# A change to a kernel

A Trainium2 kernel in Tile for eight cores. Each change is traced through the code before it is run; then its result is given, and at the end why.

## The inputs

From the reference program:

~~~python
D_MODEL = 1024
BATCH = 1
SEQ = 512
DEPTH = 1
GRID_W = 64
CTX_LEN = 256
HEAD_DIM = 64
A_HEADS = 4
A_KV_HEADS = 2
A_WIDTH = A_HEADS * HEAD_DIM
A_KV_WIDTH = A_KV_HEADS * HEAD_DIM
HY_WIDTH = 256
HY_ORDER = 2
HY_IN = (HY_ORDER + 1) * HY_WIDTH
HY_BANDS = 16
HY_EMB_DIM = 1 + 2 * HY_BANDS
HY_HIDDEN = 64
HY_FILTER_CH = 2 * HY_ORDER * HY_WIDTH
HY_FAST_DECAY = 0.3
HY_SLOW_DECAY = 1.5
HY_TARGET = 1e-2
D_HEADS = 4
D_VALUE_DIM = 2 * HEAD_DIM
D_WIDTH = D_HEADS * D_VALUE_DIM
D_QK_WIDTH = D_HEADS * 2 * HEAD_DIM
MIX_WIDTH = A_WIDTH + HY_WIDTH + D_WIDTH
IN_SPLITS = (A_WIDTH, A_WIDTH + A_KV_WIDTH, A_WIDTH + 2 * A_KV_WIDTH, A_WIDTH + 2 * A_KV_WIDTH + HY_IN, A_WIDTH + 2 * A_KV_WIDTH + HY_IN + D_QK_WIDTH, A_WIDTH + 2 * A_KV_WIDTH + HY_IN + 2 * D_QK_WIDTH)
IN_WIDTH = A_WIDTH + 2 * A_KV_WIDTH + HY_IN + 2 * D_QK_WIDTH + D_WIDTH
D_FF = 2816
ROPE_THETA = 10000.0
Q_BLOCK = 128
EPS = 1e-6
kernel_name = 'hybrid_parallel_heads_flow_block'
~~~

The reference program's inputs, by name, type and shape, before any split over the cores:

~~~text
x: bfloat16 [1, 512, 1024]
c: bfloat16 [1, 1024]
ctx: bfloat16 [1, 256, 1024]
c_ctx: bfloat16 [1024]
norm1_g: bfloat16 [1, 1024]
norm2_g: bfloat16 [1, 1024]
w_mod: bfloat16 [1, 1024, 6144]
b_mod: bfloat16 [1, 6144]
w_in: bfloat16 [1, 1024, 2816]
qn_a: bfloat16 [1, 64]
kn_a: bfloat16 [1, 64]
qn_d: bfloat16 [1, 64]
kn_d: bfloat16 [1, 64]
lam_q1: bfloat16 [1, 64]
lam_k1: bfloat16 [1, 64]
lam_q2: bfloat16 [1, 64]
lam_k2: bfloat16 [1, 64]
hy_conv_w: bfloat16 [1, 3, 768]
hy_conv_b: bfloat16 [1, 768]
hy_fw1: bfloat16 [1, 33, 64]
hy_fb1: bfloat16 [1, 64]
hy_fw2: bfloat16 [1, 64, 64]
hy_fb2: bfloat16 [1, 64]
hy_fw3: bfloat16 [1, 64, 1024]
hy_fb3: bfloat16 [1, 1024]
hy_freq: bfloat16 [1, 64]
hy_bias: bfloat16 [1, 2, 256]
g_out: bfloat16 [1, 1024]
w_out: bfloat16 [1, 1024, 1024]
w_up: bfloat16 [1, 1024, 5632]
ffn_conv_w: bfloat16 [1, 3, 2816]
ffn_conv_b: bfloat16 [1, 2816]
w_down: bfloat16 [1, 2816, 1024]
~~~

## The kernel

This version passes the check below. Parts that the changes do not touch are left out, as marked.

~~~python
import math
import ml_dtypes
import numpy as np
import concourse.bass as bass
from concourse import mybir
F32 = mybir.dt.float32
F32R = mybir.dt.float32r
BF16 = mybir.dt.bfloat16
ACT = mybir.ActivationFunctionType
ALU = mybir.AluOpType
AX = mybir.AxisListType
EPS = 1e-6
GROUPS = [list(range(8))]
ALL = ("core_a", "core_b", "hbm")
def input_shard_spec():
    return {
        "x": (None, ALL, None),
        "ctx": (None, ALL, None),
        "norm2_g": (None, ALL),
        "hy_bias": (None, None, ALL),
        "w_out": (None, None, ALL),
        "ffn_conv_w": (None, None, ALL),
        "ffn_conv_b": (None, ALL),
        "w_down": (None, ALL, None),
    }
def _tables():
# ... lines 27 to 46 left out
    decay = np.exp(-tt[:, None] * np.abs(dl)[None]).astype(np.float32)
    ident = np.eye(128, dtype=np.float32)
    L = np.zeros((128, 128), np.float32)
    for i in range(64):
# ... lines 51 to 59 left out
    cst = np.concatenate([L, bo, msk.reshape(128, 384)], 1).astype(ml_dtypes.bfloat16)
    return rope, dft, rot, z, decay, cst, ident.astype(ml_dtypes.bfloat16)
def kernel(tc, ins, outs):
    nc = tc.nc
# ... lines 64 to 75 left out
    V, S, G, T, Q = nc.vector, nc.scalar, nc.gpsimd, nc.tensor, nc.sync
# ... lines 77 to 82 left out
    ):
        REG = {}
        top = [0]
        def tl(name, shape, dt=F32, on=None, at=0):
            size = int(np.prod(shape[1:])) * (2 if dt == BF16 else 4)
            size = (size + 31) // 32 * 32
            if on is None:
                off = top[0]
                top[0] += size
                REG[name] = (off, size)
            else:
                off = REG[on][0] + at
                assert at + size <= REG[on][1], (name, on, at, size, REG[on])
                REG[name] = (off, size)
            return sb.tile(shape, dt, name=name, offset=off)
        def tmp(tag, shape, dt=F32, bufs=None):
            nb = {"f512": 4, "k0": 2, "sq": 2, "rk": 1, "jk": 1}.get(tag, bufs)
            return wk.tile(shape, dt, name=tag, tag=tag, **({"bufs": nb} if nb else {}))
        def psw(shape=(128, 1024), dt=F32):
            return pw.tile(list(shape), dt, name="w", tag="w")
        def psb(shape=(128, 512), dt=F32):
            return pb.tile(list(shape), dt, name="b", tag="b")
        def mm(o, l, r, st=True, sp=True):
            T.matmul(o, l, r, start=st, stop=sp)
        xt = tl("xt", [96, 1024], BF16)
        Q.dma_start(out=xt[0:64, :], in_=ins["x"][0])
        G.dma_start(out=xt[64:96, :], in_=ins["ctx"][0])
        v1 = tl("v1", [72, 128], BF16)
        S.dma_start(out=v1[0:8, :], in_=ins["c"][0].rearrange("(k p) -> k p", p=128))
        S.dma_start(out=v1[8:16, :], in_=ins["c_ctx"][:].rearrange("(k p) -> k p", p=128))
        ident_t = tl("ident_t", [128, 128], BF16)
        Q.dma_start(out=ident_t[:], in_=id_d[:, :])
        ident = ident_t[:]
        S.dma_start(out=v1[16:24, :], in_=ins["norm1_g"][0].rearrange("(k p) -> k p", p=128))
        S.dma_start(out=v1[24:72, :], in_=ins["b_mod"][0].rearrange("(k p) -> k p", p=128))
# ... lines 118 to 122 left out
        wi = tl("wi", [128, 8, 672], BF16)
        def lw(c0, n, off):
            Q.dma_start(out=wi[:, :, c0:c0 + n], in_=win[:, bass.ds(off, n)].rearrange("(k p) n -> p k n", p=128))
        v4 = tl("v4", [3, 64], BF16)
        G.dma_start(out=v4[0:1, :], in_=ins["hy_fb1"][:, :])
        G.dma_start(out=v4[1:2, :], in_=ins["hy_fb2"][:, :])
        G.dma_start(out=v4[2:3, :], in_=ins["hy_freq"][:, :])
        fw1b = tl("fw1b", [33, 64], BF16)
        G.dma_start(out=fw1b[:], in_=ins["hy_fw1"][0])
        zt = tl("zt", [128, 512], F32)
        G.dma_start(out=zt[0:33, :], in_=z_d[:, :])
        fw2b = tl("fw2b", [64, 64], BF16)
        G.dma_start(out=fw2b[:], in_=ins["hy_fw2"][0])
        v2 = tl("v2", [20, 128], BF16)
        G.dma_start(out=v2[0:1, :].rearrange("p (a n) -> p a n", a=2), in_=ins["kn_d"][:, :].unsqueeze(1).to_broadcast([1, 2, 64]))
        G.dma_start(out=v2[1:2, 0:64], in_=ins["qn_a"][:, :])
        G.dma_start(out=v2[1:2, 64:128], in_=ins["kn_a"][:, :])
        G.dma_start(out=v2[2:3, :].rearrange("p (a n) -> p a n", a=2), in_=ins["qn_d"][:, :].unsqueeze(1).to_broadcast([1, 2, 64]))
        lw(352, 128, head * 128 + 1792)
        lw(288, 64, kvh * 64 + 256)
# ... lines 143 to 166 left out
        identf = tl("identf", [128, 128], F32)
        V.tensor_copy(identf[:], ident)
        identf = identf[:]
        h1 = tl("h1", [128, 512])
# ... lines 171 to 176 left out
        def vec_t(src, r, w, name):
            p = psb([128, 128], BF16)
            T.transpose(p[0:w, 0:r], src, ident[0:r, 0:r])
            o = tl(name, [w, r], F32)
            V.tensor_copy(o[:], p[0:w, 0:r])
            return o
        jk = tl("jk0", [96, 1024], BF16)
        ssx = tl("ssx", [96, 1])
        sg = tl("sg", [128, 16])
        pxt = psb([128, 8, 96], BF16)
        for k in range(8):
            T.transpose(pxt[:, k, :], xt[:, k * 128:(k + 1) * 128], ident[0:96, 0:96])
        v1T = vec_t(v1[:], 72, 128, "v1T")
        S.activation(jk[:], xt[:], ACT.Square, accum_out=ssx[:])
# ... lines 191 to 210 left out
        V.tensor_reduce(mAv, pA[:].rearrange("p b (v h) -> p b v h", v=2), axis=AX.X, op=ALU.add)
        V.tensor_tensor(mAv, mAv, v1T[:, bass.ds(pid * 2 + 24, 2)].unsqueeze(2).to_broadcast([128, 2, 2]), op=ALU.add)
        EA = tl("EA", [128, 8, 6])
        XL = tl("XL", [128, 8, 512], BF16)
        XX = tl("XX", [128, 8, 256], BF16)
# ... lines 216 to 252 left out
        hbias = tl("hbias", [128, 2, 32], BF16)
        Q.dma_start(out=hbias[:], in_=ins["hy_bias"][0:1].to_broadcast([128, 2, 32]))
        Q.dma_start(out=cst[:, 256:640], in_=cst_d[:, 256:640])
        lamv = tl("lamv", [128, 4, 64], BF16)
        for j, n in enumerate(("lam_q1", "lam_k1", "lam_q2", "lam_k2")):
            Q.dma_start(out=lamv[:, j, :], in_=ins[n][0:1, :].to_broadcast([128, 64]))
        v5 = tl("v5", [8, 128], BF16)
        for h in range(2):
# ... lines 261 to 271 left out
        for j in range(4):
            Q.dma_start(out=wmB[:, :, j, :], in_=wmod[:, bass.ds(pid * 128 + (2048 + 1024 * j), 128)].rearrange("(k p) n -> p k n", p=128))
        wup = tl("wup", [128, 8, 704], BF16)
        for j in range(2):
            Q.dma_start(out=wup[:, :, j * 352:(j + 1) * 352], in_=ins["w_up"][0][:, bass.ds(pid * 352 + 2816 * j, 352)].rearrange("(k p) n -> p k n", p=128))
        fw1f = tl("fw1f", [33, 64])
        V.tensor_copy(fw1f[:], fw1b[:])
# ... lines 279 to 283 left out
        def sine(dst, ps, bias):
            u = tmp("f512", [128, 512])
            u = u[0:64]
            V.tensor_scalar(u[:], ps, bias, frq[:], op0=ALU.add, op1=ALU.mult)
            n = tmp("f512", [128, 512])
            n = n[0:64]
            V.tensor_scalar(n[:], u[:], 12582912.0, None, op0=ALU.add)
            V.tensor_scalar(n[:], n[:], 12582912.0, None, op0=ALU.subtract)
            V.tensor_tensor(u[:], u[:], n[:], op=ALU.subtract)
            S.activation(dst, u[:], ACT.Sin, scale=6.2831850)
# ... lines 294 to 301 left out
        def table(name, src):
            o = tl(name, [128, 512])
            ov = o[:].rearrange("p (r c) -> p r c", r=8)
            G.tensor_tensor(ov, src[:, 0:8].unsqueeze(2).to_broadcast([128, 8, 64]), src[:, 8:72].unsqueeze(1).to_broadcast([128, 8, 64]), op=ALU.add)
            return o
        sint = table("sint", rt[:, 1, :])
        for j in range(3):
# ... lines 309 to 313 left out
        am = tl("am", [128, 8, 2])
        ng1 = v1T[:, 16:24].rearrange("p (r b) -> p r b", b=2).unsqueeze(3).to_broadcast([128, 4, 2, 2])
        V.scalar_tensor_tensor(am[:].rearrange("p (r b) v -> p r b v", b=2), scv, 1.0, ng1, op0=ALU.add, op1=ALU.mult)
        sh4 = tl("sh4", [128, 8, 2, 2], BF16)
# ... lines 318 to 320 left out
        WH = tl("WH", [128, 8, 672], BF16)
        WL = tl("WL", [128, 8, 384], BF16)
        CH = tl("CH", [128, 8, 448], BF16)
        CL = tl("CL", [128, 8, 256], BF16)
# ... lines 325 to 327 left out
        for k in range(8):
            w = wi[:, k, 224:480]
            S.activation(WH[:, k, 224:480], w, ACT.Copy, scale=am[:, k, 0:1])
            S.activation(CH[:, k, 0:256], w, ACT.Copy, scale=am[:, k, 1:2])
            V.scalar_tensor_tensor(WL[:, k, 128:384], w, am[:, k, 0:1], WH[:, k, 224:480], op0=ALU.mult, op1=ALU.subtract)
            V.scalar_tensor_tensor(CL[:, k, :], w, am[:, k, 1:2], CH[:, k, 0:256], op0=ALU.mult, op1=ALU.subtract)
# ... lines 334 to 339 left out
        def diag(j):
            G.tensor_tensor(rdg[:, j], identf[0:96, 0:96].unsqueeze(1).to_broadcast([96, 8, 96]), EA[0:96, :, 4 + j:5 + j].to_broadcast([96, 8, 96]), op=ALU.mult)
        diag(1)
        diag(0)
# ... lines 344 to 351 left out
        b2T, qT, kT = tl("b2T", [128, 768], F32R), tl("qT", [128, 256], F32R), tl("kT", [128, 768], F32R)
        def proj(p, c0, n, lat, ctx, ks, last=None):
            for k in ks:
                mm(p[:, 0:n], WH[:, k, c0:c0 + 128], lat(k), k == 0, False)
                mm(p[:, 0:n], WL[:, k, c0 - 96:c0 + 32], lat(k), False, False)
                if ctx:
                    mm(p[:, 512:768], CH[:, k, c0 - 224:c0 - 96], ctx(k), k == 0, False)
                    mm(p[:, 512:768], CL[:, k, c0 - 224:c0 - 96], ctx(k), False, False)
            if last is not None:
                mm(p[:, 0:n], brow[:, c0:c0 + 128], last, False, True)
                if ctx:
                    mm(p[:, 512:768], brow[:, c0:c0 + 128], ri[:, 512:768], False, True)
        def unmix(dst, p, m, copy):
            pv = p[0:m].rearrange("p (b q) t -> p b q t", b=2)
            for d0, d1, t0, t1 in ((0, 512, 0, 64), (512, 768, 64, 96)):
                copy(dst[:, d0:d1].rearrange("p (b q t) -> p b q t", b=2, q=4), pv[:, :, :, t0:t1])
        def bias_rows(c0, n):
            p = psb()
            for k in range(8):
                mm(p[0:4, 0:n], sh4[:, k].rearrange("p v h -> p (v h)"), wi[:, k, c0:c0 + n], k == 0, k == 7)
            V.tensor_copy(brow[:, c0:c0 + n], p[0:4, 0:n])
        def evac(p, n):
            k0 = tmp("k0", [128, 768], F32R)
            V.tensor_copy(k0[:, 0:n], p[:, 0:n])
            sq = tmp("sq", [128, 768], F32R)
            S.activation(sq[:, 0:n], p[:, 0:n], ACT.Square)
            return k0, sq
        def norm_pe(j, k0, sq, n, nl, rel, rec):
            psx = psb()
            mm(psx[:, 0:nl], Lg[j][:], k0[:, 0:nl])
            pss = psw()
            mm(pss[:, 0:nl], bones[:], sq[:, 0:nl], True, False)
            mm(pss[:, 0:nl], onesr[0:4, :], rel, False, True)
            if n > nl:
                mm(pss[:, nl:n], bones[:], sq[:, nl:n], True, False)
                mm(pss[:, nl:n], onesr[0:4, :], rec, False, True)
            return psx, pss
        def norm_ew(j, k0, psx, pss, n, nl, gc, sn, dst):
            k0f = k0[:].bitcast(F32)
# ... lines 391 to 402 left out
        def unmix(dst, p, b, m, copy):
            for d0, t0, nt in ((0, 0, 64), (512, 64, 32)):
                copy(dst[:, d0 + 4 * nt * b:d0 + 4 * nt * (b + 1)].rearrange("p (q t) -> p q t", q=4), p[0:m, :, t0:t0 + nt])
        p0, p1 = psw(), psw()
        proj(p0, 352, 512, lat, ctx, range(0, 8))
        for b in range(2):
# ... lines 409 to 417 left out
        for k in range(8):
            S.activation(WH[:, k, 480:672], wi[:, k, 480:672], ACT.Copy, scale=am[:, k, 0:1])
        proj(p1, 224, 512, lat, ctx, range(2, 4))
        p_mlp2 = psb()
# ... lines 422 to 436 left out
        hf = tl("hf", [128, 4, 4, 32], on="xt")
        V.tensor_tensor(hf[:], pf[:].rearrange("p t (g c) -> p t g c", g=4), dec[:].unsqueeze(2).to_broadcast([128, 4, 4, 32]), op=ALU.mult)
        ha = tl("ha", [128, 512], F32R, on="wmA", at=0)
        S.activation(ha[:], hf[:].rearrange("p t g c -> p (t g c)"), ACT.Abs)
        bias_rows(0, 224)
        pq = psb()
        def own(ap):
            return ap.rearrange("p (t c) -> p t c", t=2)[:, :, bass.ds(half * 128, 128)]
        qlat = lambda k: XL[:].rearrange("p r (t k) -> p (r t) k", k=8).rearrange("p (t c) k -> p t c k", t=2)[:, :, bass.ds(half * 128, 128), k]
        proj(pq, 96, 256, qlat, None, range(0, 8), own(ri[:, 0:512]))
# ... lines 447 to 462 left out
        rotn = tl("rotn", [128, 2, 4, 64], on="h1")
        G.tensor_tensor(rotn[:], rot[:].unsqueeze(3).to_broadcast([128, 2, 4, 64]), hn[:].unsqueeze(1).unsqueeze(1).to_broadcast([128, 2, 4, 64]), op=ALU.mult)
        for b in range(2):
            pr = psb([128, 4, 96])
            mm(pr[:], onesr[0:96, :], rdg[:, 0, 4 * b:4 * b + 4, :].rearrange("p r t -> p (r t)"))
            unmix(rb, pr, b, 128, lambda o, i: S.activation(o, i, ACT.Copy))
        for k in range(8):
            S.activation(CH[:, k, 256:448], wi[:, k, 480:672], ACT.Copy, scale=am[:, k, 1:2])
        bias_rows(480, 192)
        wdn = tl("wdn", [128, 3, 1024], BF16, on="rdg")
        Q.dma_start(out=wdn[:, 0:2, :], in_=ins["w_down"][0, 0:256, :].rearrange("(k p) n -> p k n", p=128))
        Q.dma_start(out=wdn[0:96, 2, :], in_=ins["w_down"][0, 256:352, :])
        vt = tl("vt", [128, 6, 192], BF16)
        def vproj(i):
            p = psb()
            for k in range(8):
                mm(p[:, 0:192], xl[:, i * 128:(i + 1) * 128, k] if i < 4 else xx[:, i * 128 - 512:i * 128 - 384, k], WH[:, k, 480:672] if i < 4 else CH[:, k, 256:448], k == 0, False)
            mm(p[:, 0:192], ri[:, i * 128:(i + 1) * 128], brow[:, 480:672], False, True)
            S.activation(vt[:, i, :], p[:, 0:192], ACT.Copy, scale=r6[:, i:i + 1])
        vproj(0)
        n2 = norm_pe(2, *e2, 256, 256, own(re[:, 0:512]), None)
# ... lines 484 to 489 left out
        G.tensor_scalar(hb5[:], hbias[:].rearrange("p a b -> p (a b)"), 1.0 / 512, None, op0=ALU.mult)
        kc = []
        for a in range(2):
            p = psb([128, 4, 128])
            for f in range(4):
                for k in range(4):
                    mm(p[:, f, :], dft[:, k, a, f * 128:(f + 1) * 128], hpm[:, k, :, :].rearrange("p a b -> p (a b)"), k == 0, k == 3)
            kc.append(p)
        Kr = tl("Kr", [128, 4, 64])
        Ki = tl("Ki", [128, 4, 64])
        ka = tl("ka", [128, 4, 64], on="h2f", at=0)
        kb = tl("kb", [128, 4, 64], on="h2f", at=1024)
        V.tensor_tensor(Kr[:], kc[0][:, :, 0:64], rotn[:, 0], op=ALU.mult)
        V.tensor_tensor(Ki[:], kc[0][:, :, 64:128], rotn[:, 1], op=ALU.mult)
        V.tensor_tensor(ka[:], kc[1][:, :, 0:64], rotn[:, 1], op=ALU.mult)
        V.tensor_tensor(kb[:], kc[1][:, :, 64:128], rotn[:, 0], op=ALU.mult)
        G.tensor_tensor(Kr[:], Kr[:], ka[:], op=ALU.add)
        G.tensor_tensor(Kr[:], Kr[:], hb5[:].unsqueeze(1).to_broadcast([128, 4, 64]), op=ALU.add)
        G.tensor_tensor(Ki[:], Ki[:], kb[:], op=ALU.subtract)
        def scores(q, k):
            p = psw()
            mm(p[:, 0:512], q, k[:, 0:512])
            mm(p[:, 512:768], q, k[:, 512:768])
            ng = tmp("ng", [128, 1], bufs=4)
            V.tensor_reduce(ng[:], p[:, 0:768], axis=AX.X, op=ALU.max, negate=True)
            pr = tmp("pr", [128, 768], BF16)
            rsum = tmp("rsum", [128, 1], bufs=4)
            S.activation(pr[:], p[:, 0:768], ACT.Exp, bias=ng[:], accum_out=rsum[:])
            return pr, rsum
        def probs_t(pr):
            pt = psb([128, 6, 128], BF16)
            for i in range(6):
                T.transpose(pt[:, i, :], pr[:, i * 128:(i + 1) * 128], ident)
            ptb = tmp("ptb", [128, 6, 128], BF16)
            V.tensor_copy(ptb[:, 0:3], pt[:, 0:3])
            S.activation(ptb[:, 3:6], pt[:, 3:6], ACT.Copy)
            return ptb
        def values(ptb, rsum, vcols, nv):
            po = psb()
            for i in range(6):
                mm(po[:, 0:nv], ptb[:, i, :], vt[:, i, vcols:vcols + nv], i == 0, i == 5)
            rc = tmp("rc", [128, 1], bufs=4)
            V.reciprocal(rc[:], rsum[:])
            return po, rc
        yd = tl("yd", [128, 2, 128], BF16)
        ya = tl("ya", [128, 2, 64], BF16)
        ssd = tl("ssd", [128, 2])
        sx = tl("sx", [128, 7])
        zz = tl("zz", [128, 4, 32], BF16)
        yh = tl("yh", [128, 4, 32])
        def out_a(t, po, rc):
            oa = tmp("oa", [128, 64])
            V.tensor_scalar(oa[:], po[:, 0:64], rc[:], None, op0=ALU.mult)
            jk = tmp("jka", [128, 64])
            S.activation(jk[:], oa[:], ACT.Square, accum_out=sx[:, t:t + 1])
            G.tensor_copy(ya[:, t, :], oa[:])
        def out_d0(po0, rc0):
            od = tmp("od", [128, 128])
            V.tensor_scalar(od[:], po0[:, 0:128], rc0[:], None, op0=ALU.mult)
            return od
        def out_d1(t, od, po1, rc1):
            c1 = tmp("c1", [128, 1])
            V.tensor_tensor(c1[:], rc1[:], nlam[:], op=ALU.mult)
            V.scalar_tensor_tensor(od[:], po1[:, 0:128], c1[:], od[:], op0=ALU.mult, op1=ALU.add)
            jk = tmp("jkd", [128, 128])
            S.activation(jk[:], od[:], ACT.Square, accum_out=ssd[:, t:t + 1])
            rd = tmp("rd", [128, 1])
            S.activation(rd[:], ssd[:, t:t + 1], ACT.Ln, scale=1.0 / 128, bias=epst[:])
            S.activation(rd[:], rd[:], ACT.Exp, scale=-0.5)
            return lambda: V.tensor_scalar(yd[:, t, :], od[:], rd[:], None, op0=ALU.mult)
        def conv_in(o, src):
            p = psb([128, 2, 4, 32])
            for a in range(2):
                for f in range(4):
                    for k in range(4):
                        mm(p[:, a, f, :], dft[:, k, a, f * 128:(f + 1) * 128], src[:, k, :], k == 0, k == 3)
            k0, k1 = o * 32, (o + 1) * 32
            y1 = tmp("y1", [128, 2, 4, 32])
            V.tensor_tensor(y1[:], p[:], Kr[:, :, k0:k1].unsqueeze(1).to_broadcast([128, 2, 4, 32]), op=ALU.mult)
            y2 = tmp("y2", [128, 2, 4, 32])
            V.tensor_tensor(y2[:], p[:], Ki[:, :, k0:k1].unsqueeze(1).to_broadcast([128, 2, 4, 32]), op=ALU.mult)
            y = tmp("yy", [128, 2, 4, 32], BF16)
            V.tensor_tensor(y[:, 0], y1[:, 0], y2[:, 1], op=ALU.add)
            V.tensor_tensor(y[:, 1], y1[:, 1], y2[:, 0], op=ALU.subtract)
            return y
        def conv_out(y, gate, dst):
            q = psb([128, 4, 32])
            for t in range(4):
                for a in range(2):
                    for f in range(4):
                        mm(q[:, t, :], dft[:, f, a, t * 128:(t + 1) * 128], y[:, a, f, :], a == 0 and f == 0, a == 1 and f == 3)
            V.tensor_tensor(dst, q[:], gate, op=ALU.mult)
        tq = lambda t: slice(t * 128, (t + 1) * 128)
        unit_a = lambda t: scores(qaT[64:128, tq(t)], b2T[64:128, :])
        unit_d = lambda t, c: scores(qT[64 * c:64 * c + 64, tq(t)], kT[64 * c:64 * c + 64, :])
        a0 = unit_a(0)
        v3T = vec_t(v3[:], 8, 96, "v3T")
        ph = psb()
        for k in range(8):
            mm(ph[0:96, :], WH[:, k, 0:96], lat(k), k == 0, False)
        mm(ph[0:96, :], brow[:, 0:96], ri[:, 0:512], False, True)
        a1 = unit_a(1)
        V.tensor_tensor(u0[:, 1:513], ph[0:96, :], rb[0:96, 0:512], op=ALU.mult)
        u1 = tl("u1", [96, 512], on="zt")
        S.activation(u1[:], u0[:, 1:513], ACT.Identity, scale=v3T[:, 1:2], bias=v3T[:, 3:4])
        ta0 = probs_t(a0[0])
        d00 = unit_d(0, 0)
        V.scalar_tensor_tensor(u1[:], u0[:, 0:512], v3T[:, 0:1], u1[:], op0=ALU.mult, op1=ALU.add)
        ub = tl("ub", [96, 512], BF16, on="wmA", at=3072)
        V.scalar_tensor_tensor(ub[:], u0[:, 2:514], v3T[:, 2:3], u1[:], op0=ALU.mult, op1=ALU.add)
        pa0 = values(ta0, a0[1], 0, 64)
        ta1 = probs_t(a1[0])
        d01 = unit_d(0, 1)
        out_a(0, *pa0)
        put = psb([128, 4, 96], BF16)
        for i in range(4):
            T.transpose(put[:, i, :], ub[:, i * 128:(i + 1) * 128], ident[0:96, 0:96])
        ut = tl("ut", [128, 4, 96], BF16)
        V.tensor_copy(ut[:], put[:])
        pa1 = values(ta1, a1[1], 0, 64)
        y0 = conv_in(0, ut[:, :, 0:32])
        out_a(1, *pa1)
        lq = tl("lq", [128, 2, 64])
        lv = lamv[:].rearrange("p (a b) n -> p a b n", a=2)
        G.tensor_tensor(lq[:], lv[:, :, 0, :], lv[:, :, 1, :], op=ALU.mult)
        ls = tl("ls", [128, 2])
        V.tensor_reduce(ls[:], lq[:], axis=AX.X, op=ALU.add)
        le = tl("le", [128, 2])
        S.activation(le[:], ls[:], ACT.Exp)
        nlam = tl("nlam", [128, 1])
        V.tensor_tensor(nlam[:], le[:, 1:2], le[:, 0:1], op=ALU.subtract)
        V.tensor_scalar(nlam[:], nlam[:], -0.2, None, op0=ALU.add)
        td0 = probs_t(d00[0])
        d10 = unit_d(1, 0)
        conv_out(y0, ut[:, :, 32:64], zz[:])
        pd0 = values(td0, d00[1], 64, 128)
        v2T = vec_t(v2[:], 20, 128, "v2T")
        v5T = vec_t(v5[:], 8, 128, "v5T")
        V.tensor_scalar(v2T[:, 16:20], v2T[:, 16:20], 0.8, None, op0=ALU.mult)
        G.tensor_tensor(woD[:], woD[:], v2T[:, 16:20].unsqueeze(2).to_broadcast([128, 4, 128]), op=ALU.mult)
        for h in range(2):
            G.tensor_tensor(woX[:, h], woX[:, h], v5T[:].unsqueeze(2).to_broadcast([128, 8, 128]), op=ALU.mult)
        wsum = tl("wsum", [128, 3])
        V.tensor_tensor(wsum[:, 0:2], v2T[:, 4:6], v2T[:, 6:8], op=ALU.add)
        V.tensor_tensor(wsum[:, 0:2], wsum[:, 0:2], v2T[:, 8:10], op=ALU.add)
        V.tensor_tensor(wsum[0:96, 2:3], v3T[:, 4:5], v3T[:, 5:6], op=ALU.add)
        V.tensor_tensor(wsum[0:96, 2:3], wsum[0:96, 2:3], v3T[:, 6:7], op=ALU.add)
        pB = psb([128, 4, 2])
        for j in range(4):
            for k in range(8):
                mm(pB[:, j, :], wmB[:, k, j, :], s4[:, k, 0:2], k == 0, k == 7)
        mB = tl("mB", [128, 4])
        V.tensor_reduce(mB[:], pB[:], axis=AX.X, op=ALU.add)
        V.tensor_tensor(mB[:], mB[:], v1T[:, 40:72].rearrange("p (j r) -> p j r", r=8)[:, :, bass.ds(pid, 1)].rearrange("p j o -> p (j o)"), op=ALU.add)
        y1c = conv_in(1, zz[:])
        od0 = out_d0(*pd0)
        td1 = probs_t(d01[0])
        d11 = unit_d(1, 1)
        conv_out(y1c, ut[:, :, 64:96], yh[:])
        pd1 = values(td1, d01[1], 64, 128)
        yhb = tl("yhb", [128, 4, 32], BF16)
        V.tensor_copy(yhb[:], yh[:])
        yh2 = tl("yh2", [128, 4, 32])
        V.tensor_tensor(yh2[:], yh[:], yh[:], op=ALU.mult)
        V.tensor_reduce(sx[:, 2:6], yh2[:], axis=AX.X, op=ALU.add)
        V.tensor_copy(sx[:, 6:7], mB[:, 1:2])
        EX = tl("EX", [128, 8, 7])
        EYX = tl("EYX", [128, 8, 256], BF16, on="wi", at=0)
        EYD = [tl("EYD%d" % t, [128, 8, 128], BF16, on="wi", at=4096 + 2048 * t) for t in range(2)]
        ES = [tl("ES%d" % t, [128, 8, 2]) for t in range(2)]
        EH = [tl("EH%d" % t, [128, 8, 256], BF16, on="WH", at=4096 * t) for t in range(2)]
        ED = [tl("ED0", [128, 8, 256], BF16, on="wmB", at=0), tl("ED1", [128, 8, 257], BF16, on="dft", at=0)]
        EO = [tl("EO0", [128, 2, 8, 128], BF16, on="XX", at=0), tl("EO1", [128, 2, 8, 128], BF16, on="wmB", at=4096)]
        EL = tl("EL", [1, 8, 128], BF16)
        yX = tl("yX", [128, 256], BF16)
        yD = tl("yD", [128, 256], BF16)
        pY = psb([128, 256], BF16)
        for t in range(2):
            T.transpose(pY[0:64, t * 128:(t + 1) * 128], ya[:, t, :], ident)
        for i in range(4):
            r0 = 64 + 32 * (i % 2)
            c0 = 128 * (i // 2)
            T.transpose(pY[r0:r0 + 32, c0:c0 + 128], yhb[:, i, :], ident, tile_position=(0, r0))
        S.activation(yX[:], pY[:], ACT.Copy)
        with tc.collective(replica_groups=GROUPS, shared_outs=[EX[:], EYX[:], EL[:]] + [e[:] for p in (EYD, ES, EH, ED, EO) for e in p], sems=13) as cc:
            sems = list(cc.sems)
            def gather(dst, src, pat="R p f -> S p R f", how="repeat"):
                s = sems.pop()
                inc = cc.remote_dma_broadcast_einops(dst, src, remote_sem=s, **{how: pat})
                cc.wait_inc(s, inc, acquire=[dst])
            def send_d(t):
                p = psb([128, 128], BF16)
                T.transpose(p[:], yd[:, t, :], ident)
                V.tensor_copy(yD[:, t * 128:(t + 1) * 128], p[:])
                gather(EYD[t][:], yD[:, t * 128:(t + 1) * 128])
            gather(EX[:], sx[:])
            gather(EYX[:], yX[:])
            r8 = tl("r8", [128, 2, 4])
            YX = [tl("YX%d" % t, [128, 8, 128], BF16, on="CH", at=3072 + 2048 * t) for t in range(2)]
            def scales():
                V.tensor_reduce(r8[:, :, 0:2], EX[:, :, 0:2].rearrange("p (a h) j -> p j h a", h=2), axis=AX.X, op=ALU.add)
                V.tensor_reduce(r8[:, :, 2:4], EX[:, :, 2:6].rearrange("p r (j g) -> p j g r", j=2), axis=AX.X, op=ALU.add)
                S.activation(r8[:], r8[:], ACT.Ln, scale=1.0 / 256, bias=epst[:])
                S.activation(r8[:], r8[:], ACT.Exp, scale=-0.5)
            def diag8(t):
                d8 = tl("d8%d" % t, [128, 4, 128], BF16, on="CH", at=1024 * t)
                V.tensor_tensor(d8[:], ident.unsqueeze(1).to_broadcast([128, 4, 128]), r8[:, t, :].unsqueeze(2).to_broadcast([128, 4, 128]), op=ALU.mult)
                return d8
            def rows8(t, d8):
                p = psb()
                for h in range(2):
                    o = p[:, h * 128:(h + 1) * 128]
                    mm(o, masks[:, 0, :], d8[:, h, :], True, False)
                    mm(o, masks[:, 1, :], d8[:, 2, :], False, False)
                    mm(o, masks[:, 2, :], d8[:, 3, :], False, True)
                MB = tl("MB%d" % t, [128, 256], BF16, on="CH", at=2048 + 512 * t)
                S.activation(MB[:], p[:, 0:256], ACT.Copy)
                return MB
            def scaled(t, MB):
                EYv = EYX[:].rearrange("p (a h) (t f) -> p a h t f", h=2, t=2)[:, :, :, t, :]
                Yv = YX[t][:].rearrange("p (a h) f -> p a h f", h=2)
                for a in range(4):
                    V.tensor_tensor(Yv[:, a], EYv[:, a], MB[:].rearrange("p (h f) -> p h f", h=2), op=ALU.mult)
            a2 = tl("a2", [128, 1])
            g2d = tl("g2d", [128, 128], BF16)
            identr = tl("identr", [128, 128], F32R)
            x1T = tl("x1T", [128, 512], F32R, on="CL", at=0)
            sq2 = tl("sq2", [128, 512], F32R, on="CL", at=2048)
            xg = tl("xg", [128, 512], BF16, on="WL", at=0)
            r2 = tl("r2", [128, 2, 2])
            d4 = tl("d4", [128, 4, 128], F32R, on="wmA", at=0)
            r2b = tl("r2b", [128, 512], on="wi", at=8192)
            def mix(t):
                px = psw([128, 2, 512])
                for r in range(8):
                    for g in range(2):
                        mm(px[:, g, 0:128], woX[:, g, r, :], YX[t][:, r, :], r == 0, False)
                for g in range(2):
                    for d in range(4):
                        mm(px[:, g, 0:128], woD[:, d, :], EYD[t][:, 2 * d + g, :], False, d == 3)
                return px
            def stream(t, px):
                c = slice(256 * t, 256 * t + 256)
                V.scalar_tensor_tensor(x1T[:, c].rearrange("p (g r q) -> p g r q", g=2, r=2), px[:, :, 0:128].rearrange("p g (r q) -> p g r q", r=2), mB[:, 0:1], xl[:, c, bass.ds(pid, 1)].rearrange("p (g r q) o -> p g r (q o)", g=2, r=2), op0=ALU.mult, op1=ALU.add)
                x1f = x1T[:, c].bitcast(F32)
                V.tensor_scalar(xg[:, c], x1f, a2[:], None, op0=ALU.mult)
                S.activation(sq2[:, c], x1f, ACT.Square)
                gather(EH[t][:], xg[:, c])
            def squares(t):
                p2 = psb([128, 2, 2])
                for i in range(2):
                    mm(p2[:, i, :], sq2[:, 256 * t + i * 128:256 * t + (i + 1) * 128], onesr[:, 0:2])
                s2t = tmp("s2t", [128, 2])
                V.tensor_copy(s2t[:], p2[:, :, 0])
                gather(ES[t][:], s2t[:])
            def token_scale(t):
                V.tensor_reduce(r2[:, t, :], ES[t][:].rearrange("p r j -> p j r"), axis=AX.X, op=ALU.add)
                S.activation(r2[:, t, :], r2[:, t, :], ACT.Ln, scale=1.0 / 1024, bias=epst[:])
                S.activation(r2[:, t, :], r2[:, t, :], ACT.Exp, scale=-0.5)
                for i in range(2):
                    V.tensor_scalar(d4[:, 2 * t + i, :], identf, r2[:, t, i:i + 1], None, op0=ALU.mult)
            def token_rows(t):
                p = psb()
                for i in range(2):
                    mm(p[:, i * 128:(i + 1) * 128], onesr[:], d4[:, 2 * t + i, :])
                S.activation(r2b[:, 256 * t:256 * t + 256], p[:, 0:256], ACT.Copy)
            blk = [(0, 128), (128, 128), (256, 96)]
            wcol = {0: (v2T, 4, 6, 8, 10), 1: (v2T, 5, 7, 9, 11), 2: (v3T, 4, 5, 6, 7)}
            act = tl("act", [128, 3, 512], BF16, on="WL", at=2048)
            As = [tl("As%d" % b, [128, 514], on=o) for b, o in enumerate(("b2T", "kT", "rb"))]
            Vs = [tl("Vs%d" % b, [128, 512], on=o) for b, o in enumerate(("sint", "gcos0", "gcos1"))]
            sv = tl("sv", [128, 6])
            cb = tl("cb", [128, 3])
            dn = [tl("dn0", [128, 8, 256], BF16, on="wi", at=0), tl("dn1", [128, 8, 257], BF16, on="wi", at=4096)]
            fb = tl("fb", [128, 4, 128], BF16, on="h1")
            fl = tl("fl", [1, 128], BF16)
            def shifts_pe():
                sh = tl("shb", [128, 8, 2], BF16)
                V.tensor_copy(sh[:, :, 0], EX[:, :, 6])
                V.tensor_tensor(sh[:, :, 1], EX[:, :, 6], sh[:, :, 0], op=ALU.subtract)
                p = psb([128, 6, 2])
                for b, (c0, n) in enumerate(blk):
                    for j in range(2):
                        for k in range(8):
                            mm(p[0:n, 2 * b + j, :], wup[:, k, 352 * j + c0:352 * j + c0 + n], sh[:, k, :], k == 0, k == 7)
                return p
            def shifts_ew(p):
                V.tensor_reduce(sv[:, 0:4], p[:, 0:4, :], axis=AX.X, op=ALU.add)
                V.tensor_reduce(sv[0:96, 4:6], p[0:96, 4:6, :], axis=AX.X, op=ALU.add)
                V.tensor_tensor(cb[:, 0:2], wsum[:, 0:2], sv[:, 0:4:2], op=ALU.mult)
                V.tensor_tensor(cb[:, 0:2], cb[:, 0:2], v2T[:, 10:12], op=ALU.add)
                V.scalar_tensor_tensor(cb[0:96, 2:3], wsum[0:96, 2:3], sv[0:96, 4:5], v3T[:, 7:8], op0=ALU.mult, op1=ALU.add)
                for b, (c0, n) in enumerate(blk):
                    S.activation(As[b][0:n, 0:514:513], sv[0:n, 2 * b:2 * b + 1].to_broadcast([n, 2]), ACT.Copy, scale=-1.0)
            def up(t, b):
                c0, n = blk[b]
                p = psb()
                for j in range(2):
                    for k in range(8):
                        mm(p[0:n, 256 * j:256 * j + 256], wup[:, k, 352 * j + c0:352 * j + c0 + n], EH[t][:, k, :], k == 0, k == 7)
                return p
            def glu(t, b, p, before=None):
                c0, n = blk[b]
                src, w0, w1, w2, bc = wcol[b]
                rs = r2b[0:n, 256 * t:256 * t + 256]
                u0, u1 = (0, 255) if t == 0 else (255, 512)
                m = u1 - u0
                V.tensor_tensor(As[b][0:n, 1 + 256 * t:257 + 256 * t], p[0:n, 0:256], rs, op=ALU.mult)
                a = tmp("f512", [128, 512])
                S.activation(a[0:n, 0:m], As[b][0:n, u0 + 1:u1 + 1], ACT.Identity, scale=src[0:n, w1:w1 + 1], bias=cb[0:n, b:b + 1])
                V.tensor_tensor(Vs[b][0:n, 256 * t:256 * t + 256], p[0:n, 256:512], rs, op=ALU.mult)
                if before:
                    before()
                V.scalar_tensor_tensor(a[0:n, 0:m], As[b][0:n, u0:u1], src[0:n, w0:w0 + 1], a[0:n, 0:m], op0=ALU.mult, op1=ALU.add)
                V.scalar_tensor_tensor(a[0:n, 0:m], As[b][0:n, u0 + 2:u1 + 2], src[0:n, w2:w2 + 1], a[0:n, 0:m], op0=ALU.mult, op1=ALU.add)
                ge = tmp("f512", [128, 512])
                S.activation(ge[0:n, 0:m], a[0:n, 0:m], ACT.Gelu_apprx_tanh)
                return lambda: V.scalar_tensor_tensor(act[0:n, b, u0:u1], Vs[b][0:n, u0:u1], sv[0:n, 2 * b + 1:2 * b + 2], ge[0:n, 0:m], op0=ALU.add, op1=ALU.mult)
            def down(t):
                u0, u1 = (0, 255) if t == 0 else (255, 512)
                m = u1 - u0
                ps = []
                for s in range(2):
                    w = psw([128, 2, 512])
                    ps += [w[:, 0, 0:m], w[:, 1, 0:m]]
                for s in range(4):
                    ps.append(psb()[:, 0:m])
                def part(s, b):
                    c0, n = blk[b]
                    mm(ps[s], wdn[0:n, b, s * 128:(s + 1) * 128], act[0:n, b, u0:u1], b == 0, b == 2)
                for b in range(2):
                    for s in range(8):
                        part(s, b)
                for s in range(8):
                    part(s, 2)
                    if s % 2:
                        V.tensor_copy(dn[t][:, s, 0:m], ps[s])
                    else:
                        S.activation(dn[t][:, s, 0:m], ps[s], ACT.Copy)
                gather(ED[t][:], dn[t][:], "R p S f -> S p R f", "rearrange")
            def total(t):
                p = psb([128, 2, 128])
                for i in range(2):
                    u = 255 * t + 128 * i
                    mm(p[:, i, :], x1T[:, u:u + 128], identr[:], True, False)
                    for r in range(8):
                        mm(p[:, i, :], ED[t][:, r, 128 * i:128 * i + 128], g2d[:], False, r == 7)
                V.tensor_copy(fb[:, 2 * t:2 * t + 2, :], p[:])
                gather(EO[t][:], fb[:, 2 * t:2 * t + 2, :], "R p t f -> S p t R f")
                if t:
                    q = psb([128, 128])
                    mm(q[0:1, :], x1T[:, 511:512], identr[:], True, False)
                    for r in range(8):
                        mm(q[0:1, :], ED[1][:, r, 256:257], g2d[:], False, r == 7)
                    S.activation(fl[:], q[0:1, :], ACT.Copy)
                    gather(EL[:], fl[:])
            yd0 = out_d1(0, od0, *pd1)
            td0 = probs_t(d10[0])
            yd0()
            send_d(0)
            scales()
            pd0 = values(td0, d10[1], 64, 128)
            d8 = diag8(0)
            td1 = probs_t(d11[0])
            MB = rows8(0, d8)
            od1 = out_d0(*pd0)
            pd1 = values(td1, d11[1], 64, 128)
            shp = shifts_pe()
            yd1 = out_d1(1, od1, *pd1)
            scaled(0, MB)
            yd1()
            send_d(1)
            d8 = diag8(1)
            V.scalar_tensor_tensor(a2[:], mB[:, 2:3], 1.0, v2T[:, 3:4], op0=ALU.add, op1=ALU.mult)
            px = mix(0)
            MB = rows8(1, d8)
            stream(0, px)
            scaled(1, MB)
            squares(0)
            px = mix(1)
            V.tensor_copy(identr[:], identf)
            V.tensor_scalar(g2d[:], identf, mB[:, 3:4], None, op0=ALU.mult)
            stream(1, px)
            shifts_ew(shp)
            V.memset(dn[0][:, :, 255:256], 0.0)
            squares(1)
            token_scale(0)
            token_rows(0)
            us = [up(0, 0)]
            token_scale(1)
            S.preload_act_table_set("gelu_apprx_tanh_and_others")
            us.append(up(0, 1))
            token_rows(1)
            fin = glu(0, 0, us[0])
            us.append(up(0, 2))
            fin = glu(0, 1, us[1], fin)
            us.append(up(1, 0))
            fin = glu(0, 2, us[2], fin)
            us.append(up(1, 1))
            fin = glu(1, 0, us[3], fin)
            us.append(up(1, 2))
            fin = glu(1, 1, us[4], fin)
            fin = glu(1, 2, us[5], fin)
            down(0)
            fin()
            down(1)
            total(0)
            out = outs[0][0]
            Q.dma_start(out=out[0:128, :], in_=EO[0][:, 0].rearrange("p r f -> p (r f)"))
            S.dma_start(out=out[128:255, :], in_=EO[0][0:127, 1].rearrange("p r f -> p (r f)"))
            total(1)
            Q.dma_start(out=out[255:511, :].rearrange("(t p) n -> p t n", p=128), in_=EO[1][:].rearrange("p t r f -> p t (r f)"))
            S.dma_start(out=out[511:512, :], in_=EL[:].rearrange("p r f -> p (r f)"))
~~~

## The check

Each version is built for the chip and then run in the instruction-level simulator with its race detector on. The run must end, and the outputs must be finite and agree with the reference within bounds. A version can fail by a data race, a semaphore race, a deadlock, NaN or inf, wrong values, a read of memory that it has not written, or a refusal by the build. The simulator fills memory that was never written with NaN and refuses most reads of bytes that still belong to an earlier tile. Tile gives a tile its slot at its first write; tiles of one tag take their slots in the order in which the code first writes them, while other ready work may be reordered; a deadlock over slots is found when the kernel is built. The race detector takes semaphore waits and drains, with what follows from them, as order. Queue order serves between TensorE's matmuls and transposes, except in the row-tile case below; on another engine it does not order a compute instruction's write after an earlier compute instruction's read, whatever the distance. It also counts as data races, when nothing orders them, two engines on one PSUM bank and 32-partition quadrant, reads included; two matmuls from different row tiles of one tiling mode into one bank and quadrant; and two Pool instructions in which different Q7 cores both read or both write the same 16 partitions, the cores being counted from each operand's start partition. A wait on an engine's compute instruction covers its earlier compute instructions. Most reads of SBUF or PSUM bytes last written under another tensor's name are refused, padding included.

## Change 1, to the kernel above

~~~diff
--- before.py
+++ after.py
@@ -677,9 +677,11 @@
                 s = sems.pop()
                 inc = cc.remote_dma_broadcast_einops(dst, src, remote_sem=s, **{how: pat})
                 cc.wait_inc(s, inc, acquire=[dst])
-            def send_d(t):
+            def turn_d(t):
                 p = psb([128, 128], BF16)
                 T.transpose(p[:], yd[:, t, :], ident)
+                return p
+            def send_d(t, p):
                 V.tensor_copy(yD[:, t * 128:(t + 1) * 128], p[:])
                 gather(EYD[t][:], yD[:, t * 128:(t + 1) * 128])
             gather(EX[:], sx[:])
@@ -691,9 +693,9 @@
                 V.tensor_reduce(r8[:, :, 2:4], EX[:, :, 2:6].rearrange("p r (j g) -> p j g r", j=2), axis=AX.X, op=ALU.add)
                 S.activation(r8[:], r8[:], ACT.Ln, scale=1.0 / 256, bias=epst[:])
                 S.activation(r8[:], r8[:], ACT.Exp, scale=-0.5)
-            def diag8(t):
+            def diag8(t, eng):
                 d8 = tl("d8%d" % t, [128, 4, 128], BF16, on="CH", at=1024 * t)
-                V.tensor_tensor(d8[:], ident.unsqueeze(1).to_broadcast([128, 4, 128]), r8[:, t, :].unsqueeze(2).to_broadcast([128, 4, 128]), op=ALU.mult)
+                eng.tensor_tensor(d8[:], ident.unsqueeze(1).to_broadcast([128, 4, 128]), r8[:, t, :].unsqueeze(2).to_broadcast([128, 4, 128]), op=ALU.mult)
                 return d8
             def rows8(t, d8):
                 p = psb()
@@ -705,10 +707,10 @@
                 MB = tl("MB%d" % t, [128, 256], BF16, on="CH", at=2048 + 512 * t)
                 S.activation(MB[:], p[:, 0:256], ACT.Copy)
                 return MB
-            def scaled(t, MB):
+            def scaled(t, MB, aa=range(4)):
                 EYv = EYX[:].rearrange("p (a h) (t f) -> p a h t f", h=2, t=2)[:, :, :, t, :]
                 Yv = YX[t][:].rearrange("p (a h) f -> p a h f", h=2)
-                for a in range(4):
+                for a in aa:
                     V.tensor_tensor(Yv[:, a], EYv[:, a], MB[:].rearrange("p (h f) -> p h f", h=2), op=ALU.mult)
             a2 = tl("a2", [128, 1])
             g2d = tl("g2d", [128, 128], BF16)
@@ -805,6 +807,15 @@
                 ge = tmp("f512", [128, 512])
                 S.activation(ge[0:n, 0:m], a[0:n, 0:m], ACT.Gelu_apprx_tanh)
                 return lambda: V.scalar_tensor_tensor(act[0:n, b, u0:u1], Vs[b][0:n, u0:u1], sv[0:n, 2 * b + 1:2 * b + 2], ge[0:n, 0:m], op0=ALU.add, op1=ALU.mult)
+            def down_first():
+                for s in range(4):
+                    p = psw([128, 2, 512])
+                    for j in range(2):
+                        for b, (c0, n) in enumerate(blk):
+                            f0 = (2 * s + j) * 128
+                            mm(p[:, j, 0:255], wdn[0:n, b, f0:f0 + 128], act[0:n, b, 0:255], b == 0, b == 2)
+                    S.activation(dn[0][:, 2 * s:2 * s + 2, 0:255], p[:, :, 0:255], ACT.Copy)
+                gather(ED[0][:], dn[0][:], "R p S f -> S p R f", "rearrange")
             def down(t):
                 u0, u1 = (0, 255) if t == 0 else (255, 512)
                 m = u1 - u0
@@ -843,45 +854,51 @@
                         mm(q[0:1, :], ED[1][:, r, 256:257], g2d[:], False, r == 7)
                     S.activation(fl[:], q[0:1, :], ACT.Copy)
                     gather(EL[:], fl[:])
+            def spin(n):
+                p = psb()
+                for i in range(n):
+                    mm(p[:], wup[:, i % 8, 0:128], wup[:, i % 8, 128:640])
             yd0 = out_d1(0, od0, *pd1)
             td0 = probs_t(d10[0])
             yd0()
-            send_d(0)
+            send_d(0, turn_d(0))
             scales()
             pd0 = values(td0, d10[1], 64, 128)
-            d8 = diag8(0)
+            d80 = diag8(0, V)
+            d81 = diag8(1, G)
             td1 = probs_t(d11[0])
-            MB = rows8(0, d8)
+            MB0 = rows8(0, d80)
             od1 = out_d0(*pd0)
             pd1 = values(td1, d11[1], 64, 128)
+            MB1 = rows8(1, d81)
             shp = shifts_pe()
             yd1 = out_d1(1, od1, *pd1)
-            scaled(0, MB)
+            scaled(0, MB0)
             yd1()
-            send_d(1)
-            d8 = diag8(1)
+            pt1 = turn_d(1)
+            scaled(1, MB1, range(2))
+            send_d(1, pt1)
+            scaled(1, MB1, range(2, 4))
             V.scalar_tensor_tensor(a2[:], mB[:, 2:3], 1.0, v2T[:, 3:4], op0=ALU.add, op1=ALU.mult)
-            px = mix(0)
-            MB = rows8(1, d8)
-            stream(0, px)
-            scaled(1, MB)
+            px0 = mix(0)
+            stream(0, px0)
+            px1 = mix(1)
             squares(0)
-            px = mix(1)
+            stream(1, px1)
+            squares(1)
+            shifts_ew(shp)
             V.tensor_copy(identr[:], identf)
             V.tensor_scalar(g2d[:], identf, mB[:, 3:4], None, op0=ALU.mult)
-            stream(1, px)
-            shifts_ew(shp)
             V.memset(dn[0][:, :, 255:256], 0.0)
-            squares(1)
+            us = [up(0, 0)]
             token_scale(0)
             token_rows(0)
-            us = [up(0, 0)]
             token_scale(1)
             S.preload_act_table_set("gelu_apprx_tanh_and_others")
             us.append(up(0, 1))
-            token_rows(1)
             fin = glu(0, 0, us[0])
             us.append(up(0, 2))
+            token_rows(1)
             fin = glu(0, 1, us[1], fin)
             us.append(up(1, 0))
             fin = glu(0, 2, us[2], fin)
@@ -889,8 +906,8 @@
             fin = glu(1, 0, us[3], fin)
             us.append(up(1, 2))
             fin = glu(1, 1, us[4], fin)
+            down_first()
             fin = glu(1, 2, us[5], fin)
-            down(0)
             fin()
             down(1)
             total(0)
~~~

### Trace

1. Hunks in order.
 - `send_d` is split into `turn_d` (psb tile, transpose) and `send_d(t, p)` (copy to `yD`, gather).
 - `diag8` takes an engine. `d80` goes on VectorE, `d81` on GpSimd, into `CH` at 0 and 1024.
 - `scaled` takes a range `aa`.
 - `down_first` is new: four psw tiles, writes `dn[0]`, gathers `ED[0]`. It replaces `down(0)`.
 - `spin` is defined.
 - The tail is reordered: `rows8(1)` earlier, `scaled(1)` in two halves, `mix(1)` before `squares(0)`, `shifts_ew` after `squares(1)`, `up(0,0)` before `token_scale(0)`, `token_rows(1)` after `up(0,2)`.

2. Pool sizes. The pool declarations are left out. `down(1)` holds two psw tiles (4 KiB, two banks each) and four psb tiles together, because `for b in range(2)` writes all eight `ps` before any is evacuated. The Trainium skill's PSUM page gives 8 banks per partition, so psw has 2 slots and psb has 4.

3. Is a psb slot wanted while its holder waits on later code? First-write order from `rows8(0)`: MB0 tile, pd1, MB1 tile, shp, pt1, sq0, sq1, up00, tr0, up01, up02, tr1, up10, up11, up12.
 - pd1 is freed by `out_d1`, which needs `od1`, `rc1` and `nlam` besides pd1's own PE result. The MB1 tile is freed by its own ScalarE copy.
 - shp is held until `shifts_ew`, now after `squares(1)`. The tiles written in that span are pt1, sq0 and sq1. With shp that makes four, even if none is freed early, and each is freed by its own VectorE copy.
 - up00 comes after `shifts_ew` in the code. Nothing `shifts_ew` needs comes from up00.
 - Before `glu(0,0)`: up00, tr0, up01, so three. `glu(0,0)` frees up00. Then up01, up02, tr1, so three. `glu(0,1)` frees up01. up10 follows, and so on to up12.
 The tiles that must be live together never exceed the four slots, so there is no slot cycle here.

4. psw slots. px0 is freed by `stream(0, px0)`. px1 is the second slot, freed by `stream(1, px1)`. `down_first` then takes four tiles through two slots: s=0 and s=1 fill them, s=2 needs the copy of s=0, s=3 the copy of s=1. Each copy waits only on its own six matmuls. `down(1)` then takes two more, after the copies of s=2 and s=3. This closes.

5. `down_first` accumulation. For s=0: j=0 writes `p[:, 0, 0:255]` with b=0 (start), 1, 2 (stop). j=1 does the same in `p[:, 1, ...]`, which starts 512 floats later, in the next bank. A start clears the bits of one 2 KiB bank, so the groups cannot disturb each other. `f0` is 0, 128 at s=0; 256, 384 at s=1; 512, 640 at s=2; 768, 896 at s=3: all 1024 columns of `wdn`. Block 2 uses n=96, the rows loaded by `wdn[0:96, 2, :]`.
 The copy reads `[128, 2, 255]` across two banks into `dn[0][:, 2s:2s+2, 0:255]`; shapes agree. The advanced-details page of the Trainium skill says one instruction may read multiple PSUM banks. ScalarE's output is bf16 in SBUF, so the narrow PSUM write rule does not arise.

6. Are all `act[..., 0:255]` columns written before `down_first`? The closure of `glu(0,0)` runs inside `glu(0,1)`, that of `glu(0,1)` inside `glu(0,2)`, and that of `glu(0,2)` inside `glu(1,0)`. All three precede `down_first` in code. The later closures for t=1 write 255:512, disjoint. `glu(1,1)` finishes inside `glu(1,2)`, and the last `fin()` runs before `down(1)`. This closes.

7. `dn[0]` and its neighbours. It sits on `wi` at 0..4096, where `EYX` lives. All `EYX` reads are in `scaled(0)` and both halves of `scaled(1)`, before the `V.memset(dn[0][:, :, 255:256], 0.0)` in code, so the overlap is a tracked write-after-read. Column 255 comes from the memset, 0:255 from the copies, so the gather of the whole tile reads only written bytes.
 `dn[1]` spans 4096..8208 and touches the first floats of `r2b` (at 8192). Those floats belong to t=0, and `dn[1]` is written only in `down(1)`, after every `glu`.

8. `diag8(1, G)`. All operands (`d8`, `ident`, `r8`) are in SBUF, so GpSimd's lack of PSUM access is no obstacle; other `G.tensor_tensor` calls already mix bf16 and F32. Every operand starts at partition 0, so within this instruction each Q7 core keeps to its own 16 partitions. `r8` is written by ScalarE in `scales()`, a cross-engine dependency that Tile semaphores. Regions of `CH`: d80 0..1024, d81 1024..2048, MB0 2048..2560, MB1 2560..3072, YX 3072..7168, with 7168 being CH's size. Having both diagonals alive at once is safe because they are disjoint.

9. `scaled(1)` halves: a=0,1 then a=2,3, so r=0..7 all exist before `mix(1)`. `YX[1]` ends complete, and `EYX` has arrived for `scaled(0)` already. VectorE does the first half before the copy of pt1; that half needs MB1, which needs EX, not EYD1. No circular wait across cores arises, since EX is sent before any of this.

10. Collective semaphores. Calls in order: EX, EYX, EYD0, EYD1, EH0, ES0, EH1, ES1, ED0, ED1, EO0, EO1, EL. That is 13, against `sems=13`. Order is the same on all cores. `ED[0]` keeps its pattern and shape. `token_scale(1)` needs ES1, whose sends come earlier in every core's code.

11. Moved reads. `a2` is computed before `stream(0)`. `identr` and `g2d` are written before `total`. `sv`, `cb` and the edge columns of `As` are written by `shifts_ew` before the first `glu`. `r2b` for t=0 is written by `token_rows(0)` before `glu(0,0)`; for t=1 by `token_rows(1)` before `glu(1,0)`. The Copy in `token_rows(1)` now follows the gelu table; the Trainium skill's ScalarE page says copy is in every set. The f512 sequence is unchanged. `spin` is never called, so it emits nothing.

12. Weighing. No fault survives. The riskiest new access is `down_first`'s write and gather of `dn[0]` over old `EYX` bytes. It is closed by the last `scaled(1, MB1, range(2, 4))` preceding the memset and by the memset covering column 255. The slot order, the next concern, never needs more than four psb or two psw. What remains open is the unseen pool settings. The version is expected to run to the end with correct values.

Verdict before the run: it passes the check (chance of passing: 91 in 100).

### Result

The version passed the check.

## Why change 1 passed

A near version deadlocked:

~~~text
concourse.bass_interp.DeadlockException: Deadlock detected!
Tile b_1645 (needed by I-1653, InstMatmult from kernel.py::106) is waiting for a slot of tag 'b' (without tag= or offset=, a tile's tag is its name) of pool 'pb' (bufs=4); all of that tag's slots are held by b_1614, b_1642, b_1643, b_1644.
If the tiles on a line above must be live at the same time, raise bufs= for their tag or give some of them another tag.
Core 0, ins I-1654, InstMatmult from kernel.py::106 deadlocked waiting for instruction I-1653, InstMatmult from kernel.py::106 to start in instruction I-1654
[cut]
~~~

From that version to this one:

~~~diff
--- before.py
+++ after.py
@@ -808,4 +808,13 @@
                 S.activation(ge[0:n, 0:m], a[0:n, 0:m], ACT.Gelu_apprx_tanh)
                 return lambda: V.scalar_tensor_tensor(act[0:n, b, u0:u1], Vs[b][0:n, u0:u1], sv[0:n, 2 * b + 1:2 * b + 2], ge[0:n, 0:m], op0=ALU.add, op1=ALU.mult)
+            def down_first():
+                for s in range(4):
+                    p = psw([128, 2, 512])
+                    for j in range(2):
+                        for b, (c0, n) in enumerate(blk):
+                            f0 = (2 * s + j) * 128
+                            mm(p[:, j, 0:255], wdn[0:n, b, f0:f0 + 128], act[0:n, b, 0:255], b == 0, b == 2)
+                    S.activation(dn[0][:, 2 * s:2 * s + 2, 0:255], p[:, :, 0:255], ACT.Copy)
+                gather(ED[0][:], dn[0][:], "R p S f -> S p R f", "rearrange")
             def down(t):
                 u0, u1 = (0, 255) if t == 0 else (255, 512)
@@ -898,5 +907,5 @@
             us.append(up(1, 2))
             fin = glu(1, 1, us[4], fin)
-            down(0)
+            down_first()
             fin = glu(1, 2, us[5], fin)
             fin()
~~~

The easiest place to break was the PSUM slots of tag `b` where the t=0 down projection now comes before `fin = glu(1, 2, us[5], fin)`. At that point `up(1, 2)` still holds one `psb` tile, which only that `glu` reads. The near version had `down(0)` in this place. `down` writes eight outputs, four of them `psb`, before it evacuates any, because `for b in range(2)` covers every `s` first. Four plus the held one makes five.

The message gives `bufs=4` for `pb`, with `b_1645` waiting while `b_1614`, `b_1642`, `b_1643` and `b_1644` hold the slots. Likely `b_1614` is the `up(1, 2)` tile and the other three are `down(0)`'s. The blocked matmul stops those three from finishing, and the release of `b_1614` stands later in the code, likely behind `down(0)`'s copies on VectorE.

`p = psw([128, 2, 512])` in `down_first` keeps this right. It takes no `b` slot, and each tile is evacuated by its own `S.activation(dn[0][:, 2 * s:2 * s + 2, 0:255], ...)` after six matmuls. The older kernel was protected by running `down(0)` after `glu(1, 2)`. The rule that live tiles of one tag may not exceed its slots comes from the message.

On a chip. No chip run of this version is shown, and a pass in the simulator leaves that open.

The trace in hindsight. Step 4 decided it: four `psw` tiles pass through two slots, each with its own copy. Step 3 counted the `psb` tiles up to up12, but no step says that up12 is still live at `down_first`, which is why `down(0)` could not stand there; the trace ranked the `dn[0]` overlap above it. The "now" in step 11 misleads: the Copy in `token_rows(1)` stood after the gelu preload before the change too. Step 2 rested on left-out pool declarations and inferred four and two; the message confirms four for `pb`, while two for `psw` follows from the remaining four banks and is not printed. The pass settles the open doubt about pool settings for this version.

To carry over. When a block that holds several PSUM tiles at once is moved ahead of the reader of an earlier tile, count the live tiles per tag at that point, the earlier one included, against the tag's slots. Evacuating each tile before the next but one, from another tag, keeps the count low.
